# A change to a kernel

A Trainium2 kernel in Tile for eight cores. Each change is traced through the code before it is run; then its result is given, and at the end why.

## The inputs

From the reference program:

~~~python
D_MODEL = 2048
BATCH = 1
SEQ = 512
DEPTH = 1
HEAD_DIM = 128
N_HEADS = D_MODEL // HEAD_DIM
N_FOX_HEADS = N_HEADS // 2
N_NSA_HEADS = N_HEADS - N_FOX_HEADS
NSA_GROUP = 4
NSA_KV_HEADS = N_NSA_HEADS // NSA_GROUP
D_MIX = (N_FOX_HEADS + N_NSA_HEADS) * HEAD_DIM
CMP_BLOCK = 32
CMP_STRIDE = 16
SLC_BLOCK = 64
SLC_TOPK = 16
WINDOW = 512
Q_BLOCK = 128
D_FF = -(-8 * D_MODEL // (3 * 256)) * 256
RMS_EPS = 1e-6
NEG_INF = -1e30
FORCE_SCORE = 1e9
FOX_W = N_FOX_HEADS * HEAD_DIM
NSA_W = N_NSA_HEADS * HEAD_DIM
KV_W = NSA_KV_HEADS * HEAD_DIM
IN_SPLITS = (FOX_W, FOX_W, FOX_W, N_FOX_HEADS, NSA_W, KV_W, KV_W, KV_W, KV_W, KV_W, KV_W, 3 * N_NSA_HEADS)
IN_WIDTH = sum(IN_SPLITS)
kernel_name = "hybrid_fox_nsa_parallel_heads"
_drawn_inputs = setup_float32
def setup_float32(seed: int = 0) -> dict:
    key = jax.random.key(0)
    ks = jax.random.split(key, 20)
    f32 = jnp.float32
    nrm = lambda k, shape, s: jax.random.normal(k, shape, f32) * s
    gain = lambda k, shape: 1.0 + 0.02 * jax.random.normal(k, shape, f32)
    L = DEPTH
    return {
        "x": nrm(ks[0], (BATCH, SEQ, D_MODEL), 1.0),
        "attn_norm": gain(ks[1], (L, D_MODEL)),
        "w_in": nrm(ks[2], (L, D_MODEL, IN_WIDTH), D_MODEL ** -0.5),
        "fox_forget_bias": 3.0 + 0.5 * jax.random.normal(ks[3], (L, N_FOX_HEADS), f32),
        "fox_q_norm": gain(ks[4], (L, HEAD_DIM)),
        "fox_k_norm": gain(ks[5], (L, HEAD_DIM)),
        "nsa_q_norm": gain(ks[6], (L, HEAD_DIM)),
        "cmp_k_norm": gain(ks[7], (L, HEAD_DIM)),
        "slc_k_norm": gain(ks[8], (L, HEAD_DIM)),
        "win_k_norm": gain(ks[9], (L, HEAD_DIM)),
        "cmp_pos_k": nrm(ks[10], (L, CMP_BLOCK, HEAD_DIM), 0.02),
        "cmp_pos_v": nrm(ks[11], (L, CMP_BLOCK, HEAD_DIM), 0.02),
        "cmp_w_k": nrm(ks[12], (L, CMP_BLOCK, HEAD_DIM, HEAD_DIM), (CMP_BLOCK * HEAD_DIM) ** -0.5),
        "cmp_w_v": nrm(ks[13], (L, CMP_BLOCK, HEAD_DIM, HEAD_DIM), (CMP_BLOCK * HEAD_DIM) ** -0.5),
        "w_out": nrm(ks[14], (L, D_MIX, D_MODEL), D_MIX ** -0.5),
        "ffn_norm": gain(ks[15], (L, D_MODEL)),
        "w_gate": nrm(ks[16], (L, D_MODEL, D_FF), D_MODEL ** -0.5),
        "w_up": nrm(ks[17], (L, D_MODEL, D_FF), D_MODEL ** -0.5),
        "w_down": nrm(ks[18], (L, D_FF, D_MODEL), D_FF ** -0.5),
    }
def setup_float32(seed=0):
    import zlib
    import numpy as np
    out = dict(_drawn_inputs(seed))
    spreads = {}
    factors = {'attn_norm': 4.775,
     'fox_q_norm': 8.0,
     'fox_k_norm': 8.0,
     'nsa_q_norm': 8.0,
     'cmp_k_norm': 8.0,
     'slc_k_norm': 8.0,
     'win_k_norm': 8.0,
     'cmp_pos_k': 31.684,
     'cmp_pos_v': 25.34,
     'ffn_norm': 3.953}
    for name, (base, spread) in spreads.items():
        noise = np.random.default_rng([zlib.crc32(name.encode()), seed]).standard_normal(out[name].shape)
        drawn = base * np.exp(spread * noise) if base else spread * noise
        out[name] = __import__('jax').numpy.asarray(drawn.astype(out[name].dtype))
    for name, factor in factors.items():
        out[name] = (out[name] * factor).astype(out[name].dtype)
    return out
def setup_inputs():
    return {k: jnp.asarray(v).astype(jnp.bfloat16) for k, v in setup_float32(0).items()}
~~~

## The kernel

This version passes the check below.

~~~python
import numpy as np
import concourse.bass as bass
from concourse import mybir
BF = mybir.dt.bfloat16
F32 = mybir.dt.float32
F16 = mybir.dt.float16
I32 = mybir.dt.int32
ACT = mybir.ActivationFunctionType
ALU = mybir.AluOpType
AX = mybir.AxisListType
G8 = [list(range(8))]
NEG = -1e30
EPS = 1e-6
SC = 128.0 ** -0.5
NT = 4
def input_shard_spec():
    c8 = ("core_a", "core_b", "hbm")
    return {
        "cmp_pos_k": (None, c8, None),
        "cmp_pos_v": (None, c8, None),
        "cmp_w_k": (None, c8, None, None),
        "cmp_w_v": (None, c8, None, None),
        "w_out": (None, None, c8),
        "w_gate": (None, None, c8),
        "w_up": (None, None, c8),
        "w_down": (None, c8, None),
    }
def kernel(tc, ins, outs):
    nc = tc.nc
    out = outs[0][0]
    x_d = ins["x"][0]
    w_in = ins["w_in"][0].rearrange("(k p) c -> p k c", p=128)
    pid = nc.sync.partition_id()
    pid_v = nc.vector.partition_id()
    grp_v = pid_v // 4
    grp_a = nc.scalar.partition_id() // 4
    tab_np = np.zeros((8, 8), dtype=np.float32)
    tab_np[:, 0] = np.exp2(-np.arange(1, 9))
    tab_np[4:6, 1] = 1.0
    tab_np[6:8, 2] = 1.0
    tab_np[0:4, 3] = 1.0
    tab_np[4:8, 4] = -0.5
    tab_d = nc.inline_tensor(tab_np, name="core_tab")
    with (
        tc.sbuf_pool(name="cst", bufs=1) as cst,
        tc.sbuf_pool(name="wts", bufs=1) as wts,
        tc.sbuf_pool(name="act", bufs=1) as actp,
        tc.sbuf_pool(name="wk", bufs=2) as wk,
        tc.psum_pool(name="ps_mm", bufs=3) as ps_mm,
        tc.psum_pool(name="ps_s", bufs=2) as ps_s,
        tc.psum_pool(name="ps_t", bufs=2) as ps_t,
        tc.psum_pool(name="ps_o", bufs=1) as ps_o,
    ):
        nc.scalar.preload_act_table_set("natural_log_exp_and_others")
        ld = nc.sync.dma_start
        vec = cst.tile([128, 128], BF, name="vec")
        vec2 = cst.tile([128, 128], BF, name="vec2")
        xb = [actp.tile([128, 2048], BF, name=f"xb{t}", tag=f"xb{t}") for t in range(NT)]
        win = {n: wts.tile([128, 16, c], BF, name="win_" + n, tag="win_" + n) for n, c in
               (("kv", 128), ("kh", 68), ("qn", 128), ("kf", 128), ("qf", 128), ("vf", 128))}
        wout = wts.tile([128, 16, 256], BF, name="wout")
        wg = [wts.tile([128, 4, 704], BF, name=f"wg{i}") for i in range(4)]
        wx = wts.tile([128, 16, 128], BF, name="wx")
        wc = wts.tile([128, 2, 4, 128], BF, name="wc")
        xown = actp.tile([128, NT, 256], BF, name="xown")
        tab = cst.tile([128, 8], F32, name="tab")
        slope = tab[:, 0:1]
        fbias = cst.tile([128, 1], BF, name="fbias")
        nc.vector.memset(vec[:], 0.0)
        nc.vector.memset(vec2[:], 0.0)
        ld(out=vec[0:16, :], in_=ins["attn_norm"][0].rearrange("(k p) -> k p", p=128))
        def wpiece(name, c0, off, n, k0=0, k1=16):
            with nc.allow_non_contiguous_dma(reason="narrow gate columns"):
                return ld(out=win[name][:, k0:k1, c0:c0 + n], in_=w_in[:, k0:k1, bass.ds(off, n)])
        lds = []
        def load_x(t):
            lds.append(ld(out=xb[t][:], in_=x_d[t * 128:(t + 1) * 128, :]))
        for t in range(NT):
            load_x(t)
        for k0 in (0, 8):
            lds.append(wpiece("kv", 0, pid * 128 + (pid + 2) // 8 * 256 + 4104, 128, k0, k0 + 8))
        ld(out=tab[:], in_=tab_d[bass.ds(pid, 1), :].partition_broadcast(128))
        for i, n in enumerate(["fox_q_norm", "fox_k_norm", "nsa_q_norm", "cmp_k_norm", "slc_k_norm", "win_k_norm"]):
            ld(out=vec2[16 + i:17 + i, :], in_=ins[n][0:1, :])
        ld(out=vec2[22:24, :], in_=ins["ffn_norm"][0].rearrange("(k p) -> k p", p=128)[bass.ds(pid * 2, 2), :])
        ld(out=vec2[32:36, :], in_=ins["cmp_pos_k"][0])
        ld(out=vec2[36:40, :], in_=ins["cmp_pos_v"][0])
        lds.append(wpiece("kh", 0, pid * 64 + pid // 4 * 256 + 4872, 64))
        wpiece("kh", 64, pid + 3072, 1)
        wpiece("kh", 65, pid * 3 + 5640, 3)
        ld(out=fbias[:], in_=ins["fox_forget_bias"][0:1, bass.ds(pid, 1)].partition_broadcast(128))
        for k0 in (0, 8):
            lds.append(wpiece("qn", 0, pid * 128 + 3080, 128, k0, k0 + 8))
        for n, off in (("kf", 1024), ("qf", 0), ("vf", 2048)):
            for k0 in (0, 8):
                lds.append(wpiece(n, 0, pid * 128 + off, 128, k0, k0 + 8))
                if n == "qf" and k0 == 8:
                    gated = lds[-1]
            if n == "kf":
                for j, nn in enumerate(("cmp_w_k", "cmp_w_v")):
                    lds.append(ld(out=wc[:, j], in_=ins[nn][0].rearrange("l d e -> d l e")))
        lds.append(ld(out=wout[:, 0:8], in_=ins["w_out"][0].rearrange("(k p) c -> p k c", p=128)[:, 0:8]))
        lds.append(ld(out=wout[:, 8:16], in_=ins["w_out"][0].rearrange("(k p) c -> p k c", p=128)[:, 8:16]))
        lds.append(ld(out=xown[:], in_=x_d.rearrange("(t p) c -> p t c", p=128)[:, :, bass.ds(pid * 256, 256)]))
        wg_d = ins["w_gate"][0].rearrange("(k p) c -> p k c", p=128)
        wu_d = ins["w_up"][0].rearrange("(k p) c -> p k c", p=128)
        for i in range(4):
            for j in (0, 2):
                lds.append(ld(out=wg[i][:, j:j + 2], in_=wg_d[:, i * 4 + j:i * 4 + j + 2, :]))
        wu, wdn = [], []
        WU = ("kv", "qn", "kf", "qf")
        WD = ("xT0", "xT1", "xT2", "xT3", "vf", "kh")
        def load_wu(i):
            wu.append(wts.tile([128, 4, 704], BF, name=f"wu{i}", tag="win_" + WU[i]))
            for j in (0, 2):
                lds.append(ld(out=wu[i][:, j:j + 2], in_=wu_d[:, i * 4 + j:i * 4 + j + 2, :]))
        def load_wd(k):
            n_ = 128 if k < 5 else 64
            if k < 4:
                wdn.append(actp.tile([128, 2048], BF, name=f"wdn{k}", tag=WD[k]))
            else:
                wdn.append(wts.tile([128, 2048], BF, name=f"wdn{k}", tag="win_" + WD[k]))
            lds.append(ld(out=wdn[k][0:n_, :], in_=ins["w_down"][0][k * 128:k * 128 + n_, :]))
        def chain_loads():
            for a, b in zip(lds[3:], lds):
                tc.add_manual_dep(a.ins, b.ins.name, mybir.DependencyInfo(mybir.DependencyClass.Sync, mybir.DependencyReason.DATA),
                                  reason="few loads in flight")
        ones = cst.tile([128, 128], F32, name="ones")
        nc.vector.memset(ones[:], 1.0)
        zero = cst.tile([128, 128], F32, name="zero")
        nc.vector.memset(zero[:], 0.0)
        identf = cst.tile([128, 128], F32, name="identf")
        nc.gpsimd.affine_select(out=identf[:], in_=ones[:], compare_op=ALU.is_equal, fill=0.0, base=0,
                                pattern=[[-1, 128]], channel_multiplier=1)
        ident = cst.tile([128, 128], BF, name="ident")
        nc.vector.tensor_copy(ident[:], identf[:])
        ident16 = cst.tile([128, 128], F16, name="ident16")
        nc.vector.tensor_copy(ident16[:], identf[:])
        epst = cst.tile([128, 1], F32, name="epst")
        nc.vector.memset(epst[:], EPS)
        ones_bf = cst.tile([128, 128], BF, name="ones_bf")
        nc.vector.memset(ones_bf[:], 1.0)
        onec = cst.tile([128, 1], F32, name="onec")
        nc.vector.memset(onec[:], 1.0)
        mhalf = cst.tile([128, 1], F32, name="mhalf")
        nc.vector.memset(mhalf[:], -0.5)
        open_sends, turn = [], [0]
        def close_sends():
            while open_sends:
                cc, slot, src = open_sends.pop(0)
                cc.wait_inc(slot, nc.gpsimd.remote_dma_broadcast_local_sem_inc, acquire_for_writing=[src], block_collective=True)
        def exchange(dst, src, repeat=None, rearrange=None):
            stream = "abc"[turn[0] % 3]
            turn[0] += 1
            with tc.collective(replica_groups=G8, shared_outs=[dst], sems=2, stream=stream) as cc:
                recv, done = cc.sems
                inc = cc.remote_dma_broadcast_einops(dst, src, remote_sem=recv, repeat=repeat, rearrange=rearrange, local_sem=done)
                cc.wait_inc(recv, inc, acquire=[dst])
            close_sends()
            open_sends.append((cc, done, src))
        def rstd(dst, ms_in, scale):
            p, n = dst.shape[0], dst.shape[-1]
            tmp = wk.tile([128, 32], F32, name="rs_tmp")
            nc.scalar.activation(tmp[0:p, 0:n], ms_in, ACT.Ln, bias=epst[0:p], scale=scale)
            nc.scalar.activation(dst, tmp[0:p, 0:n], ACT.Exp, scale=-0.5)
        gT = cst.tile([128, 128], F32, name="gT")
        def gains(v, c0, c1):
            gps = ps_t.tile([128, 1024], BF, name="tp")
            nc.tensor.transpose(gps[:, 0:128], v[:], ident[:])
            nc.vector.tensor_copy(gT[:, c0:c1], gps[:, c0:c1])
        xT = [actp.tile([128, 16, 128], F16, name=f"xT{t}", tag=f"xT{t}") for t in range(NT)]
        hxs = {}
        def stats(t):
            hxs[t] = wk.tile([128, 2048], F16, name="hx", tag="hx")
            ssx = wk.tile([128, 2], F32, name="ssx")
            nc.scalar.activation(hxs[t][:], xb[t][:], ACT.Square, accum_out=ssx[:, 0:1])
            rx = wk.tile([128, 1], F32, name="rx")
            rstd(rx[:], ssx[:, 0:1], 1.0 / 2048)
            return rx
        def scale(t, rx):
            nc.vector.tensor_scalar(out=hxs[t][:], in0=xb[t][:], scalar1=rx[:], scalar2=None, op0=ALU.mult)
        def xpose(t, i):
            tp = ps_t.tile([128, 1024], F16, name="tp")
            for j in range(8):
                k = i * 8 + j
                nc.tensor.transpose(tp[:, j * 128:(j + 1) * 128], hxs[t][:, k * 128:(k + 1) * 128], ident16[:])
            return tp
        def xevac(t, i, tp, act=False):
            if act:
                for j in range(8):
                    nc.scalar.mul(xT[t][:, i * 8 + j, :], tp[:, j * 128:(j + 1) * 128], gT[:, i * 8 + j:i * 8 + j + 1])
            else:
                nc.vector.tensor_tensor(out=xT[t][:, i * 8:i * 8 + 8, :], in0=tp[:].rearrange("p (a b) -> p a b", a=8),
                                        in1=gT[:, i * 8:i * 8 + 8].unsqueeze(2).to_broadcast([128, 8, 128]), op=ALU.mult)
        hT = {n: actp.tile([128, 512], F16, name=n + "T") for n in ("qf", "kf", "qn", "ks", "kw")}
        vf = actp.tile([128, NT, 128], F16, name="vf")
        vnsa = actp.tile([128, NT, 2, 128], F16, name="vnsa")
        kvp = actp.tile([128, 512], F16, name="kvp")
        kvall = actp.tile([128, 8, 512], F16, name="kvall")
        khp = actp.tile([128, NT, 64], F16, name="khp")
        khall = actp.tile([128, 8, NT, 64], F16, name="khall", tag="khall")
        fb = actp.tile([128, 512], F32, name="fb")
        z = actp.tile([128, NT, 4], F32, name="z")
        gates = actp.tile([128, NT, 3], F32, name="gates")
        kcT = actp.tile([128, 32], F16, name="kcT")
        vcT = actp.tile([128, 128], F16, name="vcT")
        nc.vector.memset(vcT[:], 0.0)
        vc = actp.tile([128, 128], F16, name="vc")
        pc = actp.tile([128, NT, 128], F16, name="pc")
        nc.vector.memset(pc[:], 0.0)
        oT = [actp.tile([128, 2, 128], F16, name=f"oT{t}") for t in range(NT)]
        x1 = [actp.tile([128, 256], F32, name=f"x1_{t}") for t in range(NT)]
        pay = [actp.tile([128, 258], BF, name=f"pay{t}") for t in range(NT)]
        fin = [actp.tile([128, 256], BF, name=f"fin{t}") for t in range(NT)]
        oall, x1all = {}, {}
        ut = cst.tile([128, 128], F32, name="ut")
        nc.gpsimd.affine_select(out=ut[:], in_=ones[:], compare_op=ALU.is_ge, fill=0.0, base=0,
                                pattern=[[1, 128]], channel_multiplier=-1)
        trib = cst.tile([128, 128], BF, name="trib")
        nc.gpsimd.affine_select(out=trib[:], in_=zero[:], compare_op=ALU.is_ge, fill=NEG, base=0,
                                pattern=[[-1, 128]], channel_multiplier=1)
        kpos = cst.tile([128, 512], F32, name="kpos")
        nc.gpsimd.iota(kpos[:], pattern=[[1, 512]], base=0, channel_multiplier=0, allow_small_or_imprecise_dtypes=True)
        abias = cst.tile([128, 512], F32, name="abias")
        cb0 = cst.tile([128, 32], F32, name="cb0")
        cbias = cst.tile([128, NT, 32], F32, name="cbias")
        gqk = cst.tile([128, 3], F32, name="gqk")
        gkv = cst.tile([128, 3], F32, name="gkv")
        def late_consts():
            gains(vec2, 16, 40)
            nc.vector.tensor_copy(gqk[:], gT[:, 16:19])
            nc.vector.tensor_scalar(out=gqk[:, 0:1], in0=gT[:, 16:17], scalar1=SC, scalar2=None, op0=ALU.mult)
            nc.vector.tensor_scalar(out=gqk[:, 2:3], in0=gT[:, 18:19], scalar1=SC, scalar2=None, op0=ALU.mult)
            nc.vector.scalar_tensor_tensor(out=gkv[:, 0:1], in0=gT[:, 20:21], scalar=tab[:, 1:2], in1=tab[:, 3:4], op0=ALU.mult, op1=ALU.add)
            nc.vector.scalar_tensor_tensor(out=gkv[:, 1:2], in0=gT[:, 21:22], scalar=tab[:, 2:3], in1=gkv[:, 0:1], op0=ALU.mult, op1=ALU.add)
        def bias_consts():
            nc.vector.tensor_scalar(out=abias[:], in0=kpos[:], scalar1=slope, scalar2=None, op0=ALU.mult)
            nc.gpsimd.affine_select(out=abias[:, 384:512], in_=abias[:, 384:512], compare_op=ALU.is_ge, fill=NEG, base=0,
                                    pattern=[[-1, 128]], channel_multiplier=1)
            nc.vector.tensor_scalar(out=cb0[:], in0=kpos[:, 0:32], scalar1=slope, scalar2=16.0, op0=ALU.mult, op1=ALU.mult)
            for t in range(NT):
                nc.gpsimd.affine_select(out=cbias[:, t, :], in_=cb0[:], compare_op=ALU.is_ge, fill=NEG, base=128 * t - 31,
                                        pattern=[[-16, 32]], channel_multiplier=1)
        def piece_t(ps, name, t, c=128, at=None):
            at = t if at is None else at
            for k in range(16):
                nc.tensor.matmul(ps[0:c, at * 128:(at + 1) * 128], lhsT=win[name][:, k, :], rhs=xT[t][:, k, :], start=(k == 0), stop=(k == 15))
        def mm_tile():
            return ps_mm.tile([128, 512], F32, name="mm")
        def sq_of(ps):
            sq = wk.tile([128, 256], BF, name="sq")
            nc.scalar.activation(sq[:], ps[:, 0:256], ACT.Square)
            return sq
        def normed(dst, ps, sq, gain, pw):
            sp = ps_s.tile([128, 512], F32, name="s")
            nc.tensor.matmul(sp[:, 0:256], lhsT=ones_bf[:], rhs=sq[:], start=True, stop=True)
            cf = wk.tile([128, 256], F32, name="cf")
            nc.scalar.activation(cf[:], sp[:, 0:256], ACT.Ln, bias=epst[:], scale=1.0 / 128)
            nc.scalar.activation(cf[:], cf[:], ACT.Exp, scale=pw)
            return nc.vector.scalar_tensor_tensor(out=dst, in0=ps[:, 0:256], scalar=gain, in1=cf[:], op0=ALU.mult, op1=ALU.mult)
        def send_kv_a(psA, sqA):
            normed(kvp[:, 0:256], psA, sqA, gkv[:, 1:2], tab[:, 4:5])
        def send_kv_b(psB, sqB):
            last = normed(kvp[:, 256:512], psB, sqB, gkv[:, 1:2], tab[:, 4:5])
            tc.add_manual_dep(gated.ins, last.ins.name, mybir.DependencyInfo(mybir.DependencyClass.Sync, mybir.DependencyReason.DATA),
                              reason="the key exchange goes first")
            exchange(kvall[:], kvp[:], repeat="R p f -> S p R f")
        def proj_kh(ps):
            kh = wk.tile([68, 512], F32, name="kh", tag="f32s", bufs=3)
            nc.vector.tensor_copy(kh[:], ps[0:68, :])
            tp = ps_s.tile([128, 512], F32, name="s")
            for t in range(NT):
                nc.tensor.transpose(tp[:, t * 68:(t + 1) * 68], kh[:, t * 128:(t + 1) * 128], identf[0:68, 0:68])
            tv = tp[:, 0:272].rearrange("p (t c) -> p t c", t=NT)
            nc.vector.tensor_copy(khp[:], tv[:, :, 0:64])
            nc.vector.tensor_copy(z[:], tv[:, :, 64:68])
            exchange(khall[:], khp[:], repeat="R p t d -> S p R t d")
        def v_copy(ps):
            vT = wk.tile([128, 256], F16, name="vT")
            nc.scalar.copy(vT[:], ps[:, 0:256])
            return vT
        def v_fox(h, vT):
            tp = ps_t.tile([128, 1024], F16, name="tp")
            for t in range(2):
                nc.tensor.transpose(tp[:, t * 128:(t + 1) * 128], vT[:, t * 128:(t + 1) * 128], ident16[:])
            nc.vector.tensor_copy(vf[:, 2 * h:2 * h + 2, :].rearrange("p t d -> p (t d)"), tp[:, 0:256])
        def fox_gate():
            y = wk.tile([128, 4, NT], F32, name="zy")
            nc.vector.tensor_tensor(out=y[:, 0, :], in0=z[:, :, 0], in1=fbias[:].to_broadcast([128, NT]), op=ALU.add)
            nc.scalar.activation(y[:, 1, :], y[:, 0, :], ACT.Abs)
            nc.scalar.activation(y[:, 2, :], y[:, 1, :], ACT.Exp, scale=-1.0)
            nc.scalar.activation(y[:, 3, :], y[:, 2, :], ACT.Ln, bias=onec[:])
            lf = wk.tile([128, NT], F32, name="lf")
            nc.vector.scalar_tensor_tensor(out=lf[:], in0=y[:, 0, :], scalar=0.0, in1=y[:, 3, :], op0=ALU.min, op1=ALU.subtract)
            cps = ps_s.tile([128, 512], F32, name="s")
            for t in range(NT):
                lfb = wk.tile([128, 128], F32, name="lfb")
                nc.vector.tensor_scalar(out=lfb[:], in0=ones[:], scalar1=lf[:, t:t + 1], scalar2=-1.0, op0=ALU.mult, op1=ALU.mult)
                nc.tensor.matmul(cps[:, t * 128:(t + 1) * 128], lhsT=lfb[:], rhs=ut[:], start=True, stop=True)
            nc.vector.tensor_copy(fb[:, 0:128], cps[:, 0:128])
            for t in range(1, NT):
                nc.vector.tensor_scalar(out=fb[:, t * 128:(t + 1) * 128], in0=cps[:, t * 128:(t + 1) * 128],
                                        scalar1=fb[:, t * 128 - 1:t * 128], scalar2=None, op0=ALU.add)
            ge = wk.tile([128, NT, 3], F32, name="ge")
            nc.scalar.activation(ge[:], z[:, :, 1:4], ACT.Exp, scale=-1.0)
            nc.vector.tensor_scalar(out=ge[:], in0=ge[:], scalar1=1.0, scalar2=None, op0=ALU.add)
            nc.vector.reciprocal(gates[:], ge[:])
        def kv_prep():
            kv = kvall[:].rearrange("p (j g) f -> p j g f", g=2)
            nc.vector.tensor_copy(hT["ks"][:], kv[:, 2, bass.ds(grp_v, 1), :].rearrange("p o f -> p (o f)"))
            nc.scalar.copy(hT["kw"][:], kv[:, 3, bass.ds(grp_a, 1), :].rearrange("p o f -> p (o f)"))
        def v_prep():
            kh = khall[:].rearrange("p (i g h) t d -> p i g h t d", i=2, g=2)
            for i in range(2):
                nc.vector.tensor_copy(vnsa[:, :, i, :].rearrange("p t (h d) -> p h t d", h=2),
                                      kh[:, i, bass.ds(grp_v, 1)].rearrange("p o h t d -> p (o h) t d"))
        def compress():
            sel = actp.tile([128, 2, 4, 2, 31], F16, name="sel")
            kflat = kvall[:].rearrange("p r f -> p (r f)")
            cps = ps_o.tile([128, 512], F32, name="o")
            cpay = actp.tile([128, 2, 62], F32, name="cpay")
            for j in range(2):
                for g in range(2):
                    nc.vector.tensor_tensor(out=sel[:, j, :, g, :].rearrange("p i n -> p n i"), in0=kflat[:, bass.ds(pid_v * 4 + 512 * (2 * j + g), 496)].rearrange("p (n s) -> p n s", s=16)[:, :, 0:4],
                                            in1=gT[:, 32 + 4 * j:36 + 4 * j].unsqueeze(1).to_broadcast([128, 31, 4]), op=ALU.add)
            for j in range(2):
                for i in range(4):
                    nc.tensor.matmul(cps[:, j * 64:j * 64 + 62], lhsT=wc[:, j, i, :], rhs=sel[:, j, i].rearrange("p g n -> p (g n)"),
                                     start=(i == 0), stop=(i == 3))
            nc.vector.tensor_copy(cpay[:], cps[:, 0:128].rearrange("p (a b) -> p a b", a=2)[:, :, 0:62])
            return cpay
        call = actp.tile([128, 8, 2, 62], F32, name="call", tag="call")
        def compress_send(cpay):
            exchange(call[:], cpay[:], repeat="R p j n -> S p R j n")
        def compress_norm():
            raw = wk.tile([128, 2, 31], F32, name="craw", bufs=1)
            cv = call[:].rearrange("p r j (g n) -> p j g n r", g=2)
            for j in range(2):
                nc.vector.reduce_sum(raw[:, j, :], cv[:, j, bass.ds(grp_v, 1), :, :].rearrange("p o n r -> p (o n) r"), axis=AX.X)
            sq = wk.tile([128, 31], F32, name="csq", bufs=1)
            nc.vector.tensor_tensor(out=sq[:], in0=raw[:, 0, :], in1=raw[:, 0, :], op=ALU.mult)
            mp = ps_o.tile([128, 512], F32, name="o")
            nc.tensor.matmul(mp[:, 0:31], lhsT=ones[:], rhs=sq[:], start=True, stop=True)
            cr = wk.tile([128, 31], F32, name="crs", bufs=1)
            rstd(cr[:], mp[:, 0:31], 1.0 / 128)
            nc.vector.scalar_tensor_tensor(out=kcT[:, 0:31], in0=raw[:, 0, :], scalar=gT[:, 19:20], in1=cr[:], op0=ALU.mult, op1=ALU.mult)
            nc.vector.tensor_copy(vcT[:, 0:31], raw[:, 1, :])
            tp = ps_t.tile([128, 1024], F16, name="tp")
            nc.tensor.transpose(tp[:, 0:128], vcT[:], ident16[:])
            nc.scalar.copy(vc[:], tp[:, 0:128])
        pTs = {}
        um = {}
        def unit_s(b, t):
            L = 128 * (t + 1)
            qn, kn = {"f": ("qf", "kf"), "s": ("qn", "ks"), "w": ("qn", "kw")}[b]
            S = ps_s.tile([128, 512], F32, name="s")
            nc.tensor.matmul(S[:, 0:L], lhsT=hT[qn][:, t * 128:(t + 1) * 128], rhs=hT[kn][:, 0:L], start=True, stop=(b != "f"))
            if b == "f":
                nc.tensor.matmul(S[:, L - 128:L], lhsT=ident[:], rhs=trib[:], start=False, stop=True)
            bias = fb[:, 0:L] if b == "f" else abias[:, 512 - L:512]
            tb = wk.tile([128, 512], F32, name="sm_t", tag="f32s", bufs=3)
            nm = wk.tile([128, 4], F32, name="sm_n", bufs=4)
            nc.vector.tensor_tensor_reduce(out=tb[:, 0:L], in0=S[:, 0:L], in1=bias, scale=-1.0, scalar=3e38,
                                           op0=ALU.add, op1=ALU.min, accum_out=nm[:, 0:1])
            pe = wk.tile([128, 512], F16, name="sm_p", tag="sm_p", bufs=3)
            nc.scalar.activation(pe[:, 0:L], tb[:, 0:L], ACT.Exp, bias=nm[:, 0:1], scale=-1.0, accum_out=nm[:, 1:2])
            um[b, t] = (nm, pe)
        def unit_p(b, t):
            L = 128 * (t + 1)
            nm, pe = um.pop((b, t))
            nc.vector.reciprocal(nm[:, 2:3], nm[:, 1:2])
            p = wk.tile([128, 512], F16, name="p_hat", tag="p_hat", bufs=3)
            if b == "f":
                nc.vector.tensor_scalar(out=p[:, 0:L], in0=pe[:, 0:L], scalar1=nm[:, 2:3], scalar2=None, op0=ALU.mult)
            else:
                gi = 1 if b == "s" else 2
                nc.vector.tensor_scalar(out=p[:, 0:L], in0=pe[:, 0:L], scalar1=nm[:, 2:3], scalar2=gates[:, t, gi:gi + 1],
                                        op0=ALU.mult, op1=ALU.mult)
            um[b, t] = p
        def unit_t(b, t):
            transposed(um.pop((b, t)), t + 1, (b, t), 0 if b == "s" else 1)
        def transposed(p, nb, key, eng):
            tp = ps_t.tile([128, 1024], F16, name="tp")
            for j in range(nb):
                nc.tensor.transpose(tp[:, j * 128:(j + 1) * 128], p[:, j * 128:(j + 1) * 128], ident16[:])
            pT = actp.tile([128, nb * 128], F16, name="pT_%s_%d" % key)
            if eng == 0:
                nc.vector.tensor_copy(pT[:], tp[:, 0:nb * 128])
            else:
                nc.scalar.copy(pT[:], tp[:, 0:nb * 128])
            pTs[key] = pT
        def attend_cmp(h):
            t0 = 2 * h
            S = ps_s.tile([128, 512], F32, name="s")
            for t in range(2):
                nc.tensor.matmul(S[:, t * 32:t * 32 + 31], lhsT=hT["qn"][:, (t0 + t) * 128:(t0 + t + 1) * 128], rhs=kcT[:, 0:31], start=True, stop=True)
            sb = wk.tile([128, 2, 31], F32, name="c_s")
            nc.vector.tensor_tensor(out=sb[:], in0=S[:, 0:64].rearrange("p (t n) -> p t n", t=2)[:, :, 0:31], in1=cbias[:, t0:t0 + 2, 0:31], op=ALU.add)
            mx = wk.tile([128, 4, 2], F32, name="c_m")
            nc.vector.reduce_max(mx[:, 0, :], sb[:], axis=AX.X)
            nc.vector.tensor_scalar(out=mx[:, 1, :], in0=mx[:, 0, :], scalar1=-1e29, scalar2=None, op0=ALU.max)
            nc.vector.tensor_tensor(out=sb[:], in0=sb[:], in1=mx[:, 1, :].unsqueeze(2).to_broadcast([128, 2, 31]), op=ALU.subtract)
            nc.scalar.activation(sb[:], sb[:], ACT.Exp)
            return sb, mx
        def cmp_probs(h, sb, mx):
            t0 = 2 * h
            nc.vector.reduce_sum(mx[:, 2, :], sb[:], axis=AX.X)
            nc.vector.tensor_scalar(out=mx[:, 2, :], in0=mx[:, 2, :], scalar1=1e-30, scalar2=None, op0=ALU.max)
            nc.vector.reciprocal(mx[:, 3, :], mx[:, 2, :])
            nc.vector.tensor_tensor(out=mx[:, 3, :], in0=mx[:, 3, :], in1=gates[:, t0:t0 + 2, 0], op=ALU.mult)
            nc.vector.tensor_tensor(out=pc[:, t0:t0 + 2, 0:31], in0=sb[:], in1=mx[:, 3, :].unsqueeze(2).to_broadcast([128, 2, 31]), op=ALU.mult)
        def cmp_xpose(h):
            transposed(pc[:, 2 * h:2 * h + 2, :].rearrange("p t n -> p (t n)"), 2, ("c", h), 1)
        def pv(t):
            o = ps_o.tile([128, 512], F32, name="o")
            for j in range(t + 1):
                nc.tensor.matmul(o[:, 0:128], lhsT=vf[:, j, :], rhs=pTs["f", t][:, j * 128:(j + 1) * 128], start=(j == 0), stop=(j == t))
            first = True
            for i, b in enumerate("sw"):
                for j in range(t + 1):
                    nc.tensor.matmul(o[:, 128:256], lhsT=vnsa[:, j, i, :], rhs=pTs[b, t][:, j * 128:(j + 1) * 128], start=first, stop=False)
                    first = False
            nc.tensor.matmul(o[:, 128:256], lhsT=vc[:], rhs=pTs["c", t // 2][:, (t % 2) * 128:(t % 2 + 1) * 128], start=False, stop=True)
            nc.scalar.copy(oT[t][:].rearrange("p b f -> p (b f)"), o[:, 0:256])
            oall[t] = wk.tile([128, 8, 2, 128], F16, name="oall", tag="oall", bufs=2)
            exchange(oall[t][:], oT[t][:], repeat="R p b f -> S p R b f")
        def stage_W(t):
            wp = ps_s.tile([128, 512], F32, name="s")
            n = 0
            for b in range(2):
                for rr in range(8):
                    nc.tensor.matmul(wp[:, 0:256], lhsT=oall[t][:, rr, b, :], rhs=wout[:, b * 8 + rr, :], start=(n == 0), stop=(n == 15))
                    n += 1
            nc.vector.tensor_tensor(out=x1[t][:], in0=wp[:, 0:256], in1=xown[:, t, :], op=ALU.add)
            sq = wk.tile([128, 256], BF, name="sq1")
            st = wk.tile([128, 1], F32, name="st1")
            nc.scalar.activation(sq[:], x1[t][:], ACT.Square, accum_out=st[:])
            nc.vector.tensor_copy(pay[t][:, 256:258].bitcast(F32), st[:])
            xbs[t] = wk.tile([128, 256], BF, name="x1b")
            nc.vector.tensor_copy(xbs[t][:], x1[t][:])
        xbs = {}
        def stage_Wt(t):
            xb = xbs[t]
            tp = ps_t.tile([128, 1024], BF, name="tp")
            for i in range(2):
                nc.tensor.transpose(tp[:, i * 128:(i + 1) * 128], xb[:, i * 128:(i + 1) * 128], ident[:])
            nc.vector.tensor_tensor(out=pay[t][:, 0:256].rearrange("p (a b) -> p a b", a=2),
                                    in0=tp[:, 0:256].rearrange("p (a b) -> p a b", a=2),
                                    in1=gT[:, 22:24].unsqueeze(2).to_broadcast([128, 2, 128]), op=ALU.mult)
            x1all[t] = actp.tile([128, 8, 258], BF, name=f"x1all{t}", tag=f"xb{t}")
            exchange(x1all[t][:].bitcast(I32), pay[t][:].bitcast(I32), repeat="R p f -> S p R f")
        r2s = {}
        def pre(t):
            ms = wk.tile([128, 2], F32, name="ms1")
            st = wk.tile([128, 8], F32, name="st8")
            nc.gpsimd.tensor_copy(st[:], x1all[t][:, :, 256:258].bitcast(F32).rearrange("p r o -> p (r o)"))
            for h in (4, 2, 1):
                nc.gpsimd.tensor_tensor(out=st[:, 0:h], in0=st[:, 0:h], in1=st[:, h:2 * h], op=ALU.add)
            nc.gpsimd.tensor_scalar(out=ms[:, 0:1], in0=st[:, 0:1], scalar1=1.0 / 2048, scalar2=EPS, op0=ALU.mult, op1=ALU.add)
            nc.gpsimd.tensor_tensor(out=ms[:, 1:2], in0=ms[:, 0:1], in1=mhalf[:], op=ALU.pow)
            rb = wk.tile([128, 128], F32, name="rb")
            nc.vector.tensor_scalar(out=rb[:], in0=ones[:], scalar1=ms[:, 1:2], scalar2=None, op0=ALU.mult)
            r2s[t] = rb
        def stage_GU(t, mid=None):
            def mts(ps, w, nm):
                for m in range(nm):
                    for k in range(16):
                        nc.tensor.matmul(ps[:, m * 128:(m + 1) * 128], lhsT=w(k)[:, m * 128:(m + 1) * 128],
                                         rhs=x1all[t][:, k // 2, (k % 2) * 128:(k % 2 + 1) * 128], start=(k == 0), stop=(k == 15))
            hh = wk.tile([128, 6, 128], BF, name="hh")
            pg = mm_tile()
            mts(pg, lambda k: wg[k // 4][:, k % 4, 0:512], 4)
            rp = ps_s.tile([128, 512], F32, name="s")
            nc.tensor.matmul(rp[:, 0:128], lhsT=r2s[t][:], rhs=identf[:], start=True, stop=True)
            r2 = wk.tile([128, 128], F32, name="r2")
            nc.vector.tensor_copy(r2[:], rp[:, 0:128])
            pu = mm_tile()
            mts(pu, lambda k: wu[k // 4][:, k % 4, 0:512], 4)
            px = mm_tile()
            mts(px[:, 0:128], lambda k: wg[k // 4][:, k % 4, 512:640], 1)
            mts(px[:, 128:256], lambda k: wu[k // 4][:, k % 4, 512:640], 1)
            mts(px[:, 256:384], lambda k: wx[:, k, :], 1)
            gs = wk.tile([128, 4, 128], BF, name="gs", tag="sm_p", bufs=3)
            r2b = r2[:].unsqueeze(1).to_broadcast([128, 4, 128])
            nc.vector.tensor_tensor(out=gs[:], in0=pg[:].rearrange("p (a b) -> p a b", a=4), in1=r2b, op=ALU.mult)
            sg = wk.tile([128, 4, 128], BF, name="sg", tag="p_hat", bufs=3)
            nc.scalar.activation(sg[:], gs[:], ACT.Silu)
            us = wk.tile([128, 4, 128], BF, name="us")
            nc.vector.tensor_tensor(out=us[:], in0=pu[:].rearrange("p (a b) -> p a b", a=4), in1=r2b, op=ALU.mult)
            nc.vector.tensor_tensor(out=hh[:, 0:4, :], in0=us[:], in1=sg[:], op=ALU.mult)
            if mid:
                mid()
            xs = wk.tile([128, 3, 128], BF, name="xs")
            nc.vector.tensor_tensor(out=xs[:], in0=px[:, 0:384].rearrange("p (a b) -> p a b", a=3),
                                    in1=r2[:].unsqueeze(1).to_broadcast([128, 3, 128]), op=ALU.mult)
            sx = wk.tile([128, 2, 128], BF, name="sx")
            nc.scalar.activation(sx[:, 0, :], xs[:, 0, :], ACT.Silu)
            nc.scalar.activation(sx[0:64, 1, :], xs[0:64, 2, :], ACT.Silu)
            nc.vector.tensor_tensor(out=hh[:, 4, :], in0=xs[:, 1, :], in1=sx[:, 0, :], op=ALU.mult)
            u5 = wk.tile([64, 128], BF, name="u5")
            nc.vector.tensor_copy(u5[:], xs[64:128, 2, :])
            nc.vector.tensor_tensor(out=hh[0:64, 5, :], in0=u5[:], in1=sx[0:64, 1, :], op=ALU.mult)
            return hh
        def stage_D(t, hh):
            dpay = wk.tile([128, 8, 256], BF, name="dpay", tag="hx")
            drcv = wk.tile([128, 8, 256], BF, name="drcv", tag="oall", bufs=2)
            for c in range(4):
                dp = ps_mm.tile([128, 512], F32, name="mm")
                for k in range(6):
                    np_ = 128 if k < 5 else 64
                    nc.tensor.matmul(dp[:], lhsT=hh[0:np_, k, :], rhs=wdn[k][0:np_, c * 512:(c + 1) * 512], start=(k == 0), stop=(k == 5))
                dst = dpay[:, 2 * c:2 * c + 2, :].rearrange("p a b -> p (a b)")
                if c % 2 == 0:
                    nc.scalar.copy(dst, dp[:])
                else:
                    nc.vector.tensor_copy(dst, dp[:])
            exchange(drcv[:], dpay[:], rearrange="R p S f -> S p R f")
            drs[t] = drcv
        def stage_F(t):
            drcv = drs[t]
            if t == NT - 1:
                rp = ps_o.tile([128, 512], F32, name="o")
                for rr in range(8):
                    nc.tensor.matmul(rp[:, 0:256], lhsT=ident[:], rhs=drcv[:, rr, :], start=(rr == 0), stop=(rr == 7))
                nc.vector.tensor_tensor(out=fin[t][:], in0=rp[:, 0:256], in1=x1[t][:], op=ALU.add)
            else:
                rs = wk.tile([128, 256], F32, name="dsum")
                nc.vector.reduce_sum(rs[:], drcv[:].rearrange("p r f -> p f r"), axis=AX.X)
                nc.vector.tensor_tensor(out=fin[t][:], in0=rs[:], in1=x1[t][:], op=ALU.add)
            oout = actp.tile([128, 8, 256], BF, name="oout", tag=("khall", "kvall")[t % 2])
            exchange(oout[:], fin[t][:], repeat="R p f -> S p R f")
            ld(out=out[t * 128:(t + 1) * 128, :], in_=oout[:].rearrange("p r f -> p (r f)"))
        E = mybir.EngineType
        with tc.manual_schedule(engines={E.PE, E.Activation, E.DVE, E.Pool}):
            gains(vec, 0, 16)
            rx = stats(0)
            scale(0, rx)
            tps = {}
            for t in range(NT):
                for i in range(2):
                    tps[t, i] = xpose(t, i)
                    if t == 2 and i == 1:
                        late_consts()
                        bias_consts()
                        pa, pb, pkh = mm_tile(), mm_tile(), mm_tile()
                        piece_t(pa, "kv", 0)
                        piece_t(pa, "kv", 1)
                    if i == 0 and t + 1 < NT:
                        rx = stats(t + 1)
                    xevac(t, i, tps[t, i], act=(t >= 2 and i == 1))
                    if i == 0 and t + 1 < NT:
                        scale(t + 1, rx)
            sqa = sq_of(pa)
            piece_t(pb, "kv", 2, at=0)
            send_kv_a(pa, sqa)
            piece_t(pb, "kv", 3, at=1)
            sqb = sq_of(pb)
            piece_t(pkh, "kh", 0, 68)
            send_kv_b(pb, sqb)
            for t in range(1, NT):
                piece_t(pkh, "kh", t, 68)
            load_wu(0)
            GAIN = {"qn": gqk[:, 2:3], "kf": gqk[:, 1:2], "qf": gqk[:, 0:1]}
            fillers = [(n, t) for h in range(2) for n in ("qn", "kf", "qf", "vf") for t in (2 * h, 2 * h + 1)]
            pend, cur = [], {}
            def later(n, h, ps):
                if n == "vf":
                    vT = v_copy(ps)
                    pend.append(lambda: v_fox(h, vT))
                else:
                    sq = sq_of(ps)
                    pend.append(lambda: normed(hT[n][:, h * 256:h * 256 + 256], ps, sq, GAIN[n], -0.5))
            def fill():
                n = None
                if fillers:
                    n, t = fillers.pop(0)
                    if t % 2 == 0:
                        cur[n] = mm_tile()
                    piece_t(cur[n], n, t, at=t % 2)
                todo = pend[:]
                del pend[:]
                for f in todo:
                    f()
                if n and t % 2 == 1:
                    later(n, t // 2, cur.pop(n))
                    if n == "vf" and t == 3:
                        for k in range(6):
                            load_wd(k)
                        chain_loads()
                    elif t == 3:
                        load_wu({"qn": 1, "kf": 2, "qf": 3}[n])
            fill()
            proj_kh(pkh)
            fill()
            fill()
            fox_gate()
            fill()
            kv_prep()
            cpay = compress()
            compress_send(cpay)
            units = [(b, t) for h in range(2) for bs in ("sw", "f") for t in (2 * h, 2 * h + 1) for b in bs]
            units.insert(6, None)
            nu = len(units)
            cs = {}
            for i in range(16):
                if i < nu and units[i]:
                    unit_s(*units[i])
                if i == 1:
                    v_prep()
                if 1 <= i <= nu and units[i - 1]:
                    unit_p(*units[i - 1])
                if 2 <= i < nu + 2 and units[i - 2]:
                    unit_t(*units[i - 2])
                fill()
                if i == 4:
                    compress_norm()
                if i == 5:
                    cs[0] = attend_cmp(0)
                if i == 6:
                    cmp_probs(0, *cs[0])
                if i == 7:
                    cmp_xpose(0)
                    pv(0)
                if i == 9:
                    pv(1)
                    cs[1] = attend_cmp(1)
                if i == 10:
                    cmp_probs(1, *cs[1])
                if i == 11:
                    cmp_xpose(1)
                if i == 12:
                    stage_W(0)
                if i == 13:
                    stage_Wt(0)
                if i == 14:
                    pv(2)
                    stage_W(1)
                if i == 15:
                    stage_Wt(1)
                    pre(0)
                    pv(3)
                    pre(1)
            for i in range(4):
                nc.vector.tensor_copy(wx[:, i * 4:i * 4 + 4, 0:64], wg[i][:, :, 640:704])
                nc.vector.tensor_copy(wx[:, i * 4:i * 4 + 4, 64:128], wu[i][:, :, 640:704])
            hs, drs = {}, {}
            hs[0] = stage_GU(0)
            stage_W(2)
            stage_W(3)
            stage_Wt(2)
            pre(2)
            hs[1] = stage_GU(1, mid=lambda: (stage_Wt(3), pre(3)))
            stage_D(0, hs[0])
            hs[2] = stage_GU(2, mid=lambda: stage_F(0))
            stage_D(1, hs[1])
            hs[3] = stage_GU(3, mid=lambda: stage_F(1))
            stage_D(2, hs[2])
            stage_D(3, hs[3])
            stage_F(2)
            stage_F(3)
            close_sends()
~~~

## The check

Each version is built for the chip and then run in the instruction-level simulator with its race detector on. The run must end, and the outputs must be finite and agree with the reference within bounds. A version can fail by a data race, a semaphore race, a deadlock, NaN or inf, wrong values, a read of memory that it has not written, or a refusal by the build. The simulator fills memory that was never written with NaN and refuses most reads of bytes that still belong to an earlier tile. Tile gives a tile its slot at its first write; tiles of one tag take their slots in the order in which the code first writes them, while other ready work may be reordered; a deadlock over slots is found when the kernel is built. The race detector takes semaphore waits and drains, with what follows from them, as order. Queue order serves between TensorE's matmuls and transposes, except in the row-tile case below; on another engine it does not order a compute instruction's write after an earlier compute instruction's read, whatever the distance. It also counts as data races, when nothing orders them, two engines on one PSUM bank and 32-partition quadrant, reads included; two matmuls from different row tiles of one tiling mode into one bank and quadrant; and two Pool instructions in which different Q7 cores both read or both write the same 16 partitions, the cores being counted from each operand's start partition. A wait on an engine's compute instruction covers its earlier compute instructions. Most reads of SBUF or PSUM bytes last written under another tensor's name are refused, padding included.

## Change 1, to the kernel above

~~~diff
--- before.py
+++ after.py
@@ -31,9 +31,6 @@
     x_d = ins["x"][0]
     w_in = ins["w_in"][0].rearrange("(k p) c -> p k c", p=128)
     pid = nc.sync.partition_id()
-    pid_v = nc.vector.partition_id()
-    grp_v = pid_v // 4
-    grp_a = nc.scalar.partition_id() // 4
     tab_np = np.zeros((8, 8), dtype=np.float32)
     tab_np[:, 0] = np.exp2(-np.arange(1, 9))
     tab_np[4:6, 1] = 1.0
@@ -122,7 +119,7 @@
                 wdn.append(wts.tile([128, 2048], BF, name=f"wdn{k}", tag="win_" + WD[k]))
             lds.append(ld(out=wdn[k][0:n_, :], in_=ins["w_down"][0][k * 128:k * 128 + n_, :]))
         def chain_loads():
-            for a, b in zip(lds[3:], lds):
+            for a, b in [(lds[i], lds[i - (3 if i < 14 else 2)]) for i in range(3, len(lds))]:
                 tc.add_manual_dep(a.ins, b.ins.name, mybir.DependencyInfo(mybir.DependencyClass.Sync, mybir.DependencyReason.DATA),
                                   reason="few loads in flight")
         ones = cst.tile([128, 128], F32, name="ones")
@@ -284,6 +281,11 @@
             for t in range(2):
                 nc.tensor.transpose(tp[:, t * 128:(t + 1) * 128], vT[:, t * 128:(t + 1) * 128], ident16[:])
             nc.vector.tensor_copy(vf[:, 2 * h:2 * h + 2, :].rearrange("p t d -> p (t d)"), tp[:, 0:256])
+        def nsa_gates():
+            ge = wk.tile([128, NT, 3], F32, name="ge")
+            nc.scalar.activation(ge[:], z[:, :, 1:4], ACT.Exp, scale=-1.0)
+            nc.vector.tensor_scalar(out=ge[:], in0=ge[:], scalar1=1.0, scalar2=None, op0=ALU.add)
+            nc.vector.reciprocal(gates[:], ge[:])
         def fox_gate():
             y = wk.tile([128, 4, NT], F32, name="zy")
             nc.vector.tensor_tensor(out=y[:, 0, :], in0=z[:, :, 0], in1=fbias[:].to_broadcast([128, NT]), op=ALU.add)
@@ -301,10 +303,6 @@
             for t in range(1, NT):
                 nc.vector.tensor_scalar(out=fb[:, t * 128:(t + 1) * 128], in0=cps[:, t * 128:(t + 1) * 128],
                                         scalar1=fb[:, t * 128 - 1:t * 128], scalar2=None, op0=ALU.add)
-            ge = wk.tile([128, NT, 3], F32, name="ge")
-            nc.scalar.activation(ge[:], z[:, :, 1:4], ACT.Exp, scale=-1.0)
-            nc.vector.tensor_scalar(out=ge[:], in0=ge[:], scalar1=1.0, scalar2=None, op0=ALU.add)
-            nc.vector.reciprocal(gates[:], ge[:])
         def kv_prep():
             kv = kvall[:].rearrange("p (j g) f -> p j g f", g=2)
             nc.vector.tensor_copy(hT["ks"][:], kv[:, 2, bass.ds(grp_v, 1), :].rearrange("p o f -> p (o f)"))
@@ -317,12 +315,14 @@
         def compress():
             sel = actp.tile([128, 2, 4, 2, 31], F16, name="sel")
             kflat = kvall[:].rearrange("p r f -> p (r f)")
-            cps = ps_o.tile([128, 512], F32, name="o")
-            cpay = actp.tile([128, 2, 62], F32, name="cpay")
             for j in range(2):
                 for g in range(2):
                     nc.vector.tensor_tensor(out=sel[:, j, :, g, :].rearrange("p i n -> p n i"), in0=kflat[:, bass.ds(pid_v * 4 + 512 * (2 * j + g), 496)].rearrange("p (n s) -> p n s", s=16)[:, :, 0:4],
                                             in1=gT[:, 32 + 4 * j:36 + 4 * j].unsqueeze(1).to_broadcast([128, 31, 4]), op=ALU.add)
+            return sel
+        def compress_mm(sel):
+            cps = ps_o.tile([128, 512], F32, name="o")
+            cpay = actp.tile([128, 2, 62], F32, name="cpay")
             for j in range(2):
                 for i in range(4):
                     nc.tensor.matmul(cps[:, j * 64:j * 64 + 62], lhsT=wc[:, j, i, :], rhs=sel[:, j, i].rearrange("p g n -> p (g n)"),
@@ -532,6 +532,9 @@
             ld(out=out[t * 128:(t + 1) * 128, :], in_=oout[:].rearrange("p r f -> p (r f)"))
         E = mybir.EngineType
         with tc.manual_schedule(engines={E.PE, E.Activation, E.DVE, E.Pool}):
+            pid_v = nc.vector.partition_id()
+            grp_v = pid_v // 4
+            grp_a = nc.scalar.partition_id() // 4
             gains(vec, 0, 16)
             rx = stats(0)
             scale(0, rx)
@@ -592,14 +595,14 @@
             fill()
             proj_kh(pkh)
             fill()
+            kv_prep()
+            sel = compress()
             fill()
-            fox_gate()
-            fill()
-            kv_prep()
-            cpay = compress()
+            cpay = compress_mm(sel)
             compress_send(cpay)
+            nsa_gates()
             units = [(b, t) for h in range(2) for bs in ("sw", "f") for t in (2 * h, 2 * h + 1) for b in bs]
-            units.insert(6, None)
+            units[6:6] = [None, None]
             nu = len(units)
             cs = {}
             for i in range(16):
@@ -607,6 +610,8 @@
                     unit_s(*units[i])
                 if i == 1:
                     v_prep()
+                if i == 2:
+                    fox_gate()
                 if 1 <= i <= nu and units[i - 1]:
                     unit_p(*units[i - 1])
                 if 2 <= i < nu + 2 and units[i - 2]:
~~~

### Trace

1. The diff, hunk by hunk.
 a. The lines setting `pid_v`, `grp_v`, `grp_a` leave the top of `kernel`.
 b. `chain_loads` pairs load i with i-3 for i<14 and with i-2 from 14 on; it touches DMA waits only.
 c. `nsa_gates` is split out of `fox_gate`; it touches `ge`, `z`, `gates`.
 d. `fox_gate` loses those four lines.
 e. `compress` splits: `sel` on VectorE, and `compress_mm` with `cps` (tag "o"), `cpay`.
 f. The partition-id lines reappear first inside `tc.manual_schedule`.
 g. Before the loop: one `fill()` fewer; `kv_prep` and `compress` before the third fill, `compress_mm` after it; `nsa_gates` before the loop; two `None` entries at units index 6.
 h. `fox_gate()` is called at i == 2.

2. Hunks a and f. Is a name or register read before it exists? The users are `kv_prep` (`grp_v`, `grp_a`), `v_prep`, `compress` (`pid_v * 4 + ...`) and `compress_norm`. All are closures, and the first call is `kv_prep()` after `proj_kh`. The three assignments are the first statements of the manual block, in the same function scope, so the cells are filled. VectorE makes `pid_v` and its uses are VectorE operands; ScalarE makes `grp_a` and `nc.scalar.copy(hT["kw"]...)` uses it. Both engines are in the manual set, so definition precedes use on each queue. The sync engine's `pid` is untouched.

3. Hunk b. The indices: x 0–3, kv 4–5, kh 6, qn 7–8, kf 9–10, wc 11–12, qf 13–14, vf 15–16, wout 17–18, xown 19, wg 20–27, wu0 28–29, wu1 30–31, wu2 32–33, wu3 34–35, wd 36–41. First trip: 3 waits on 0. Near the switch: 13 on 10, 14 on 12, 15 on 13. Last: 41 on 39. Every edge points to a smaller index, so the edges alone form no cycle. Load 11 now has no chain successor, but its matmul reader still depends on the load itself.
 Could a load wait on compute that needs a later load? `gated` is 14; its ancestors are 12, 9, 6, 3, 0, all into first-use tiles. So `send_kv_b` is eventually released. wu0 needs the kv pieces finished; wu3 needs the qf pieces; wd0 needs xT0's last reader, vf of t=0, whose weights are loads 15–16. No projection needs a load above 16, apart from wc at 11–12 for compress. The graph runs forwards, and fewer loads are in flight than before.

4. Hunk g, the fills. Fillers are qn0, qn1, kf0, kf1, qf0, qf1, vf0, vf1, then the same for t=2,3: 16 entries. Three run before the loop (qn0, qn1, kf0). Then i=0 kf1, i=1 qf0, i=2 qf1, i=3 vf0, i=4 vf1, i=5 qn2, i=6 qn3, i=7 kf2, i=8 kf3, i=9 qf2, i=10 qf3, i=11 vf2, i=12 vf3; the last pending item runs at i=13. Sixteen loop trips suffice. Pending work runs in the next fill: qn half 0 in the third fill, kf half 0 at i=1, qf half 0 at i=3, `v_fox(0)` at i=5, qn half 1 at i=7, kf half 1 at i=9, qf half 1 at i=11, `v_fox(1)` at i=13.

5. The units: s0 w0 s1 w1 f0 f1 None None s2 w2 s3 w3 f2 f3, nu = 14. Is any operand read before its write in code order? i=0: s0 reads qn columns 0:128 (third fill) and ks from `kv_prep`; both are earlier. i=4: f0 reads qf (i=3) and kf (i=1). i=8: s2 reads qn columns 256:384, written at i=7. i=12: f2 reads qf half 1 (i=11) and kf half 1 (i=9). The margins are one trip, and each holds, because `unit_s` precedes `fill()` only within its own trip.

6. Does the loop end too soon? `unit_p` of index 13 runs at i=14, `unit_t` of it at i=15 (`2 <= i < 16`). `pv(0)` at i=7 needs f0's transpose, done at i=6, plus `cmp_xpose(0)` just before it. `pv(1)` at 9 needs f1's, done at 7. `pv(2)` at 14 needs f2's, which runs earlier in trip 14, and `vf` blocks 0–2 from i=5 and i=13. `pv(3)` at 15 needs f3's, earlier in trip 15. `attend_cmp(1)` at 9 reads qn half 1 from i=7. `um.pop` finds each key once; a `None` is skipped in all three branches.

7. Hunks c, d, h. `gates` is first read by `unit_p` of s0 at i=1; `nsa_gates` writes it before the loop from `z`, which `proj_kh` wrote. Outside `fox_gate`, `fb` is read only by f units, first at i=4; `fox_gate` writes all four blocks at i=2. It reads `fbias`, `z`, `ut`, `ones`, all earlier.

8. Can the moved `fox_gate` strand a "s" slot (two PSUM slots)? At i=2 the order is `unit_s` s1, then `cps`. s1's S is last read by its `tensor_tensor_reduce`, already in the VectorE order, so the slot frees before anything that depends on `cps`. `cps` is last read by the `fb` writes inside `fox_gate`; the next "s" user, `unit_s` of w1 at i=3, follows them. `lfb` has two slots over four trips; t=2 waits for matmul t=0, already issued. No cycle.

9. Hunk e and tag "o" (one slot): `cps` in `compress_mm`, released by the `cpay` copy; `mp` at i=4; `pv(0)` at i=7. The third fill, now between `sel` and the matmuls, uses "mm" and "s", not "o". Its kf0 tile takes pb's slot, freed by `send_kv_b`'s `normed`. qf at i=1 takes pkh's, freed by `proj_kh`'s copy. `sel` is written in full over j, g and the 31×4 view before the matmuls read it.

10. Exchanges. The order remains kv, kh, compress, then oall 0 onwards, so streams a, b, c rotate the same way. VectorE now waits for `kvall` before the third fill's qn norm. Does any send need that norm? The kh send needs `khp`, written in `proj_kh` before `kv_prep`; the kv send is earlier still. No core withholds a send that a peer's `kv_prep` needs. Pool gains and loses nothing here. The oall slot for t=2 is reused at i=14 after `stage_W(0)` at 12; for t=3 at 15 after `stage_W(1)` at 14.

11. PSUM conflicts: the moved pieces work in whole-bank tiles, and the readers of `cps` depend on its matmuls. The Trainium skill's PSUM page says a `first_mm` clears bits and not data, so the four single-shot matmuls into `cps` columns keep each other's results. No new tile name appears, so space does not grow.

12. Weighing: no step left a fault. The riskiest new access is s2 at i=8 reading `hT["qn"]` half 1 after only three early fills; it is closed by the second `None`, which puts it behind the norm of trip 7. The forecast is a pass, with small doubt left for the builder's handling of register instructions in the manual block.

Verdict before the run: it passes the check (chance of passing: 88 in 100).

### Result

The version passed the check.

## Why change 1 passed

A near version read memory that it had not written, or went out of bounds:

~~~text
concourse.bass_interp.WorkerFailure: Worker process crashed during simulation: 1 (exit code 1), 2 (exit code 1), 3 (exit code 1), 4 (exit code 1), 6 (exit code 1), 7 (exit code 1)
Worker 1 raised RuntimeError: Attempt to read data for sbuf tensor qnT_212 (id: 44) accessed memory that's uninitialized
(The other workers' errors are in this exception's `raised`, and on stderr.)
~~~

From that version to this one:

~~~diff
--- before.py
+++ after.py
@@ -603,5 +603,5 @@
             nsa_gates()
             units = [(b, t) for h in range(2) for bs in ("sw", "f") for t in (2 * h, 2 * h + 1) for b in bs]
-            units.insert(6, None)
+            units[6:6] = [None, None]
             nu = len(units)
             cs = {}
~~~

A tight margin, of one trip, is `unit_s` for s2 reading `hT["qn"]` columns 256:384. Only three `fill()` calls now run before the loop, so fillers qn2 and qn3 run at i=5 and i=6. The `later` call queues that half's `normed` write, which runs in the `fill()` of i=7, after `unit_s` of the same trip.

With `units[6:6] = [None, None]`, s2 has index 8 and its matmul comes a trip after the write. With `units.insert(6, None)` it has index 7, so in code order the matmul reads qnT one `fill()` before those columns are written. The near version's message names `qnT_212` as uninitialized, and the two versions differ only in this line. The message does not name the reading instruction, but of the matmuls that read `hT["qn"]` only the one of s2 then stands before the write of its columns: half 0 is written before the loop, and w2, s3, w3 and `attend_cmp(1)` come at i=8 or later.

The starting kernel had a single `None` and was safe because its fourth pre-loop `fill()` put qn3 at i=5 and the norm at i=6, before s2 at i=7.

The rule comes from the code's issue order and from the check: most reads placed before the bytes' first write are refused, this matmul's among them. The other half-1 uses also clear: f2 at i=12 follows the qf norm at i=11. Behaviour on a chip: not run.

The trace in hindsight. The forecast was right. Step 5 decided it, with the fill count of step 4: three early fills put the qn half 1 norm in trip 7, and s2 at index 8 reads it in trip 8. Step 12 named the line that the near version lacks. Step 3 argues one edge backwards: in `tc.add_manual_dep(gated.ins, last.ins.name, ...)`, as in `chain_loads`, the first instruction waits for the second, so load 14 waits for the norm in `send_kv_b` and releases nothing there. The step's conclusion stands, because that norm needs no load of the chain above 6. The result settles step 12's remaining doubt about register instructions built inside the manual block: they build and run in the simulator.

To carry over. When a `fill()` is taken out before a software-pipelined loop, recount for each unit the trip in which its operand's deferred write runs and check that it comes strictly before the reading trip, since `unit_s` precedes `fill()` within a trip.
